# A change to a kernel

A Trainium2 kernel in Tile. Each change is traced through the code before it is run; then its result is given, and at the end why.

## The inputs

From the reference program:

~~~python
D_MODEL = 1024
BATCH = 1
SEQ = 1024
DEPTH = 2
N_MEM = 256
XA_HEADS = 4
XA_HEAD_DIM = D_MODEL // XA_HEADS
GM_CHUNK = 128
GM_INNER = D_MODEL
GM_GROUPS = 8
GM_GROUP_DIM = GM_INNER // GM_GROUPS
RW_HEAD_DIM = 64
RW_HEADS = D_MODEL // RW_HEAD_DIM
RW_DECAY_LORA = max(32, int(round(1.8 * D_MODEL ** 0.5 / 32)) * 32)
RW_AAA_LORA = max(32, int(round(1.8 * D_MODEL ** 0.5 / 32)) * 32)
RW_MV_LORA = max(32, int(round(1.3 * D_MODEL ** 0.5 / 32)) * 32)
RW_GATE_LORA = max(32, int(round(0.6 * D_MODEL ** 0.8 / 32)) * 32)
RW_GN_EPS = 64e-5
NORM_EPS = 1e-12
D_FF = -(-8 * D_MODEL // (3 * 256)) * 256
RMS_EPS = 1e-6
LN_EPS = 1e-5
kernel_name = "gmlp_rwkv7_interleaved_memxattn_sandwich"
_first_inputs = setup_inputs
_narrow_inputs = setup_inputs
~~~

The reference program's inputs, by name, type and shape:

~~~text
x: float32 [1, 1024, 1024]
mem: float32 [1, 256, 1024]
norm_gains: float32 [2, 6, 1024]
mem_norm_gains: float32 [2, 1024]
xa_wq: float32 [2, 1024, 1024]
xa_wkv: float32 [2, 1024, 2048]
xa_wo: float32 [2, 1024, 1024]
ffn_w_in: float32 [2, 1024, 5632]
ffn_w_out: float32 [2, 2816, 1024]
gm_w_in: float32 [1, 1024, 2048]
gm_b_in: float32 [1, 2048]
gm_ln_g: float32 [1, 1024]
gm_ln_b: float32 [1, 1024]
gm_w_s: float32 [1, 8, 128, 128]
gm_b_s: float32 [1, 8, 128]
gm_w_out: float32 [1, 1024, 1024]
rw_mix: float32 [1, 6, 1024]
rw_w_rkv: float32 [1, 3, 1024, 1024]
rw_w0: float32 [1, 1024]
rw_w1: float32 [1, 1024, 64]
rw_w2: float32 [1, 64, 1024]
rw_a0: float32 [1, 1024]
rw_a1: float32 [1, 1024, 64]
rw_a2: float32 [1, 64, 1024]
rw_g1: float32 [1, 1024, 160]
rw_g2: float32 [1, 160, 1024]
rw_k_k: float32 [1, 1024]
rw_k_a: float32 [1, 1024]
rw_r_k: float32 [1, 16, 64]
rw_ln_g: float32 [1, 1024]
rw_ln_b: float32 [1, 1024]
rw_w_o: float32 [1, 1024, 1024]
rw_v0: float32 [0, 1024]
rw_v1: float32 [0, 1024, 32]
rw_v2: float32 [0, 32, 1024]
~~~

## The kernel

This version passes the check below. Parts that the changes do not touch are left out, as marked.

~~~python
from contextlib import ExitStack
import concourse.bass as bass
import concourse.tile as tile
from concourse import mybir
from concourse.masks import make_identity
F32 = mybir.dt.float32
F32R = mybir.dt.float32r
BF16 = mybir.dt.bfloat16
AF = mybir.ActivationFunctionType
ALU = mybir.AluOpType
AX = mybir.AxisListType
PSUM = bass.MemoryType.PSUM
P = 128
S = 1024
D = 1024
KD = D // P
NT = S // P
D_FF = 2816
RMS_EPS = 1e-6
LN_EPS = 1e-5
class Trunk:
    def __init__(self, tc, ctx, I):
        self.tc, self.nc, self.I = tc, tc.nc, I
# ... lines 24 to 36 stand in the diff
        ep = self.main.enter_context
        self.wr = ep(self.tc.tile_pool(name="wr", bufs=wr))
        self.wp = ep(self.tc.tile_pool(name="wp", bufs=wp))
        self.t4 = ep(self.tc.tile_pool(name="t4", bufs=t4))
# ... lines 41 to 46 stand in the diff
        return self.A.tile([P, D], F32R, name="a", tag="a")
    def bank(self):
        return self.ps.tile([P, 512], F32, name="ps", tag="ps")
    def small(self, n=1):
# ... lines 51 to 59 stand in the diff
    def wsplit(self, dma_pairs):
        nc = self.nc
        raw = self.wr.tile([P, D], F32, name="wr", tag="wr")
        for dst, src in dma_pairs(raw):
            nc.sync.dma_start(dst, src)
        hi = self.wp.tile([P, D], F32R, name="wh", tag="wh")
        lo = self.wp.tile([P, D], F32R, name="wl", tag="wl")
        self.split(hi, lo, raw)
        return hi, lo
    def wcols(self, w, c0):
        def f(raw):
            return [(raw.rearrange("p (k c) -> p k c", k=KD),
                     w[:, c0:c0 + P].rearrange("(k p) c -> p k c", p=P))]
        hi, lo = self.wsplit(f)
        return hi.rearrange("p (k c) -> p k c", k=KD), lo.rearrange("p (k c) -> p k c", k=KD)
    def wrows(self, w, r0, c0=0):
        return self.wsplit(lambda raw: [(raw, w[r0:r0 + P, c0:c0 + D])])
    def mm3(self, out, ah, al, bh, bl, start, stop):
        nc = self.nc
        nc.tensor.matmul(out, lhsT=ah, rhs=bh, start=start, stop=False)
        nc.tensor.matmul(out, lhsT=ah, rhs=bl, start=False, stop=False)
        nc.tensor.matmul(out, lhsT=al, rhs=bh, start=False, stop=stop)
    def wrows2(self, w, r0, c0):
        def f(raw):
            return [(raw.rearrange("p (k c) -> p k c", k=2),
# ... lines 85 to 99 stand in the diff
                wh, wl = self.wrows2(w, kk * 2 * P, c0 + c * 512)
                for k2 in range(2):
                    k = 2 * kk + k2
# ... lines 103 to 108 stand in the diff
        out = []
        for _ in range(2):
            tl = [self.a32r() for _ in range(KD // 2)]
            out.append([tl[k // 2][:, (k % 2) * 512:(k % 2) * 512 + 512] for k in range(KD)])
        return out
    def rstd(self, ss, scale, eps):
        nc = self.nc
        n = ss.shape[1]
        v = self.small(n)
        nc.vector.tensor_scalar(v, ss, scale, eps, op0=ALU.mult, op1=ALU.add)
        s = self.small(n)
        nc.scalar.activation(s, v, AF.Sqrt)
        r = self.small(n)
        nc.vector.reciprocal(r, s)
        t = self.small(n)
        nc.vector.tensor_mul(t, r, r)
        nc.vector.tensor_mul(t, t, v)
        nc.vector.tensor_scalar(t, t, -0.5, 1.5, op0=ALU.mult, op1=ALU.add)
# ... lines 127 to 227 stand in the diff
                    for i, (hh, hl, (wh, wl)) in enumerate(group):
                        self.mm3(ps, hh[:, ts_], hl[:, ts_], wh[:, cs], wl[:, cs], i == 0, i == size - 1)
                    if first:
# ... lines 231 to 238 stand in the diff
        rows = self.tmp()
        at = 0
        for a in parts:
            nc.sync.dma_start(rows[at:at + a.shape[0], 0:P], a)
            at += a.shape[0]
        ps = self.bank()
        nc.tensor.transpose(ps[:, :n], rows[:n, 0:P], self.ident[:n, :n])
# ... lines 246 to 252 stand in the diff
        nc.sync.dma_start(wsv, w_s.rearrange("g t s -> t g s"))
        nc.gpsimd.affine_select(out=wsv, in_=wsv, pattern=[[0, KD], [-1, P]], base=0, channel_multiplier=1,
                                compare_op=ALU.is_ge, fill=0.0)
        wt = self.tmp()
        wth, wtl = self.a32r(), self.a32r()
# ... lines 258 to 268 left out
        for j in range(2):
            ps = self.bank()
            for i in range(4):
                gs = slice((4 * j + i) * P, (4 * j + i + 1) * P)
                nc.tensor.matmul(ps[:, i * P:(i + 1) * P], lhsT=lb[:, gs], rhs=wt[:, gs], start=True, stop=True)
            js = slice(j * 512, j * 512 + 512)
# ... lines 275 to 335 stand in the diff
            ps = self.bank()
            for i in range(2):
                k = 2 * j + i
                for t in range(2):
                    nc.tensor.transpose(ps[:, i * 256 + t * P:i * 256 + (t + 1) * P], ms[t][:, k * P:(k + 1) * P], self.ident)
# ... lines 341 to 356 stand in the diff
            for mt in range(2):
                a = slice(mt * P, (mt + 1) * P)
# ... lines 359 to 437 stand in the diff
        for k in range(KD):
            self.nc.gpsimd.memset(sel[0:64, k, 2 * k:2 * k + 1], 1.0)
            self.nc.gpsimd.memset(sel[64:128, k, 2 * k + 1:2 * k + 2], 1.0)
        return sel
    def rwkv_consts(self, pool):
# ... lines 443 to 456 left out
        nc.gpsimd.affine_select(out=self.sel2, in_=self.sel2, pattern=[[1, P]], base=0, channel_multiplier=-64, compare_op=ALU.is_ge, fill=0.0)
        nc.gpsimd.affine_select(out=self.sel2, in_=self.sel2, pattern=[[-1, P]], base=63, channel_multiplier=64, compare_op=ALU.is_ge, fill=0.0)
# ... lines 459 to 473 stand in the diff
            t = self.tmp()
            for k2 in range(2):
                k = 2 * kk + k2
                c = t[:, k2 * 512:k2 * 512 + 512]
                nc.scalar.activation(c, hF[k][:, lo:lo + 512], AF.Copy, scale=omm[:, k:k + 1])
                s = 1 if half == 0 else 0
                nc.vector.scalar_tensor_tensor(out=c[:, s:], in0=hF[k][:, lo + s - 1:lo + 511], scalar=mix[:, k:k + 1],
                                               in1=c[:, s:], op0=ALU.mult, op1=ALU.add)
            k = 2 * kk
            for k2 in range(2):
                self.split(xh[k + k2], xl[k + k2], t[:, k2 * 512:k2 * 512 + 512])
        return xh, xl
# ... lines 486 to 491 left out
        raw = self.wr.tile([P, D], F32, name="wr", tag="wr")
        for dst, src in f(raw):
            nc.sync.dma_start(dst, src)
        hi = self.wp.tile([P, D], F32R, name="wh", tag="wh")
        lo = self.wp.tile([P, D], F32R, name="wl", tag="wl")
# ... lines 497 to 500 left out
        raw = self.wr.tile([P, D], F32, name="wr", tag="wr")
# ... lines 502 to 507 left out
    def lora_mid(self, xT, w, n, reps, c0, func, half, hi, lo):
        nc = self.nc
        ps = self.bank()
        m = reps * n
        xh, xl = xT
        for k in range(KD):
            self.mm3(ps[0:m, :], w[0][:, k, 0:m], w[1][:, k, 0:m], xh[k], xl[k], k == 0, k == KD - 1)
        sl = slice(half * 512, half * 512 + 512)
        t = self.tmp()
        if func is None:
            nc.scalar.copy(t[0:m, 0:512], ps[0:m, :])
        else:
# ... lines 520 to 545 stand in the diff
            nc.vector.tensor_scalar_max(v[0:16, sl], ssb[half][0:16, :], 1e-24)
        nc.scalar.activation(s[0:16, :], v[0:16, :], AF.Sqrt)
        nc.vector.reciprocal(r[0:16, :], s[0:16, :])
# ... lines 549 to 553 left out
        def lora(name, i, w1, w2, func, b):
# ... lines 555 to 561 stand in the diff
                o = self.tmp()
                for half in range(2):
                    sl = slice(half * 512, half * 512 + 512)
                    ps = self.bank()
                    nc.tensor.matmul(ps, lhsT=st[:, ms], rhs=th[:, sl], start=True, stop=False)
                    nc.tensor.matmul(ps, lhsT=st[0:64, ms], rhs=tl[0:64, sl], start=False, stop=True)
# ... lines 568 to 579 stand in the diff
        wA = self.lora_in(W["g1"], 0, P, 1)
# ... lines 581 to 587 stand in the diff
        st = self.lora_stack(W["g2"], P, 32)
        for m in range(KD):
            ms = slice(m * P, (m + 1) * P)
            o = self.tmp()
            for half in range(2):
                sl = slice(half * 512, half * 512 + 512)
                ps = self.bank()
                self.mm3(ps, g2h[:, ms], g2l[:, ms], gh[:, sl], gl[:, sl], True, False)
                nc.tensor.matmul(ps, lhsT=st[0:64, ms], rhs=gh2[0:64, sl], start=False, stop=False)
                nc.tensor.matmul(ps, lhsT=st[0:32, ms], rhs=gl2[0:32, sl], start=False, stop=True)
# ... lines 598 to 604 stand in the diff
            if c == 0:
                vs[t] = self.a32()
            nc.scalar.copy(vs[t][:, c * 512:c * 512 + 512], ps)
            if c == 1:
# ... lines 609 to 615 stand in the diff
        sl = slice(half * 512, half * 512 + 512)
# ... lines 617 to 633 left out
        nc.scalar.activation(ee, L, AF.Exp, scale=-kdec)
        nc.scalar.activation(ei, L, AF.Exp, scale=kdec)
        T["D"] = R["D"].tile([P, 9], F32, name="D", tag="D")
        nc.vector.tensor_mul(T["D"][:, 0:7], ck(ee)[:, 0:7, 63], em[:, 1:8])
        nc.vector.tensor_copy(T["D"][:, 7:8], ck(ee)[:, 7, 63:64])
        nc.vector.tensor_copy(T["D"][:, 8:9], em[:, 0:1])
        kkn, km = tt(), tt()
        ps = self.bank()
        nc.tensor.matmul(ps, lhsT=self.sel2, rhs=rnp, start=True, stop=True)
# ... lines 643 to 683 left out
        for pi, T in enumerate(Ts):
# ... lines 685 to 705 left out
        X = R["inv"].tile([64, 32, 32], F32, name="invX", tag="invP", bufs=1)
# ... lines 707 to 713 left out
        for pi, T in enumerate(Ts):
# ... lines 715 to 754 left out
    def rwkv_chunks(self, R, Ts, ps_, half, states):
# ... lines 756 to 765 left out
        for c in range(8):
            for pi, p in enumerate(ps_):
                T = Ts[pi]
# ... lines 769 to 809 left out
    def rwkv_post(self, R, T, p, half, d, C):
        nc = self.nc
        sl = slice(half * 512, half * 512 + 512)
# ... lines 813 to 822 left out
        ss = self.small(8)
# ... lines 824 to 826 left out
        ps = self.bank()
        for t in range(4):
            nc.tensor.transpose(ps[:, t * P:(t + 1) * P], yc[:, t * P:(t + 1) * P], self.ident)
        nc.scalar.activation(z, ps, AF.Identity, scale=C["ln_g"][:, p:p + 1], bias=C["ln_b"][:, p:p + 1])
        vt, bo = ld("vt"), ld("bo")
        nc.sync.dma_start(vt.rearrange("p (t c) -> p t c", t=4), d["v"][sl, p * P:(p + 1) * P].rearrange("(t p) c -> p t c", p=P))
        nc.sync.dma_start(bo, d["bo"][p, :, sl])
        pv = self.bank()
        for t in range(4):
            nc.tensor.transpose(pv[:, t * P:(t + 1) * P], vt[:, t * P:(t + 1) * P], self.ident)
        nc.vector.tensor_mul(bo, bo, pv)
        nc.gpsimd.tensor_add(z, z, bo)
        g = ld("g")
# ... lines 840 to 848 stand in the diff
        states = {}
        with ExitStack() as ctx:
            def pool(n, bufs):
                R[n] = ctx.enter_context(self.tc.tile_pool(name="r" + n, bufs=bufs))
            for n, bufs in (("ld", 5), ("tt", 5), ("inv", 1), ("D", 8)):
                pool(n, bufs)
            self.rwkv_consts(ctx.enter_context(self.tc.tile_pool(name="rconst", bufs=1)))
            def solve(ps_, half):
                Ts = [self.rwkv_prep(R, p, half, d, C) for p in ps_]
# ... lines 858 to 864 stand in the diff
            for i, (ps_, half) in enumerate(batches):
                Ts, DZ = nxt
                self.rwkv_merge(R, Ts, DZ)
# ... lines 868 to 876 left out
        zc = []
        for half in range(2):
            xh, xl = self.chunks()
            for kk in range(KD // 2):
                t = self.tmp()
                nc.sync.dma_start(t.rearrange("p (k t) -> p k t", k=2),
                                  d["z"][2 * kk:2 * kk + 2, :, half * 512:half * 512 + 512].rearrange("k p t -> p k t"))
# ... lines 884 to 890 stand in the diff
        for i, n in enumerate(("w0", "a0", "k_k", "k_a", "r_k", "ln_g", "ln_b")):
            C[n] = cols[:, 48 + 8 * i:56 + 8 * i]
        C["omm"] = self.const.tile([P, 48], F32, name="omm")
        nc.vector.tensor_scalar(C["omm"], C["mix"], -1.0, 1.0, op0=ALU.mult, op1=ALU.add)
        C["omka"] = self.const.tile([P, KD], F32, name="omka")
        nc.vector.tensor_scalar(C["omka"], C["k_a"], -1.0, 1.0, op0=ALU.mult, op1=ALU.add)
        return C
def trunk(tc, ctx, I, out):
    T = Trunk(tc, ctx, I)
    ng = I["norm_gains"]
    rows = lambda a: a.rearrange("(m p) -> m p", p=P)
    cols = T.params([rows(I["gm_b_in"][0][:D]), rows(I["gm_ln_g"][0]), I["rw_mix"][0].rearrange("i (m p) -> (i m) p", p=P)]
                    + [rows(I["rw_" + n][0]) for n in ("w0", "a0", "k_k", "k_a")]
                    + [rows(I["rw_r_k"][0].rearrange("h n -> (h n)"))]
                    + [rows(I["rw_" + n][0]) for n in ("ln_g", "ln_b")])
    C = T.rwkv_params(cols[:, 16:])
    W = {"rkv": I["rw_w_rkv"][0], "o": I["rw_w_o"][0]}
    for n in ("w1", "w2", "a1", "a2", "g1", "g2"):
        W[n] = I["rw_" + n][0]
    xs = [I["x"][0]] + [T.dram([S, D]) for _ in range(5)] + [out[0]]
    gains = [ng[i, j] for i in range(2) for j in range(6)] + [None]
    def mk(n):
        def f():
# ... lines 914 to 929 stand in the diff
        "rw_mix", "rw_w_rkv", "rw_w0", "rw_w1", "rw_w2", "rw_a0", "rw_a1", "rw_a2", "rw_g1", "rw_g2",
# ... lines 931 to 936 left out
    arrays, I = {}, {}
# ... lines 938 to 940 left out
        I[name] = nc.dram_tensor(f"in_{name}", a.shape, mybir.dt.from_np(a.dtype), kind="ExternalInput").ap()
# ... lines 942 to 946 left out
~~~

## The check

Each version is built for the chip and then run in the instruction-level simulator with its race detector on. The run must end, and the outputs must be finite and agree with the reference within bounds. A version can fail by a data race, a semaphore race, a deadlock, NaN or inf, wrong values, a read of memory that it has not written, or a refusal by the build. The simulator fills memory that was never written with NaN and refuses most reads of bytes that still belong to an earlier tile. Tile gives a tile its slot at its first write; tiles of one tag take their slots in the order in which the code first writes them, while other ready work may be reordered; a deadlock over slots is found when the kernel is built.

## Change 1, to the kernel above

~~~diff
--- before.py
+++ after.py
@@ -24,13 +24,15 @@
         nc = self.nc
         ep = ctx.enter_context
         self.const = ep(tc.tile_pool(name="const", bufs=1))
-        self.sm = ep(tc.tile_pool(name="sm", bufs=16))
+        self.sm = ep(tc.tile_pool(name="sm", bufs=20))
         self.ps = ep(tc.tile_pool(name="ps", bufs=8, space=PSUM))
         self.A = ep(tc.tile_pool(name="A", bufs=32))
         self.ident = self.const.tile([P, P], F32, name="ident")
         make_identity(nc, self.ident)
+        self.junk = self.const.tile([P, 512], BF16, name="junk")
         self.ndram = 0
         self.fp32_in = False
+        self.tasks = []
         self.open_main(3, 5, 4)
     def open_main(self, wr, wp, t4):
         self.main = ExitStack()
@@ -41,6 +43,25 @@
         self.gb = ep(self.tc.tile_pool(name="gb", bufs=2))
     def close_main(self):
         self.main.close()
+    def later(self, task):
+        self.tasks.append(task)
+    def tick(self, n=1):
+        for _ in range(n):
+            if self.tasks:
+                try:
+                    next(self.tasks[0])
+                except StopIteration:
+                    self.tasks.pop(0)
+    def drain(self):
+        while self.tasks:
+            self.tick()
+    def x(self, half):
+        while half not in self.xT:
+            assert self.tasks
+            self.tick()
+        return self.xT[half]
+    def order(self, n, lead):
+        return [(m, 0) for m in range(lead)] + [(m, 1) for m in range(lead)] + [(m, h) for m in range(lead, n) for h in range(2)]
     def a32(self):
         return self.A.tile([P, D], F32, name="a", tag="a")
     def a32r(self):
@@ -51,9 +72,9 @@
         return self.sm.tile([P, n], F32, name="sm", tag="sm")
     def tmp(self):
         return self.t4.tile([P, D], F32, name="t4", tag="t4")
-    def dram(self, shape):
+    def dram(self, shape, dtype=F32):
         self.ndram += 1
-        return self.tc.dram_tile(shape, F32, name=f"scr{self.ndram}")
+        return self.tc.dram_tile(shape, dtype, name=f"scr{self.ndram}")
     def split(self, hi, lo, src):
         self.nc.scalar.copy(hi, src)
         self.nc.vector.tensor_sub(lo, src, hi)
@@ -85,15 +106,17 @@
                      w[r0:r0 + 2 * P, c0:c0 + 512].rearrange("(k p) c -> p k c", p=P))]
         hi, lo = self.wsplit(f)
         return hi.rearrange("p (k c) -> p k c", k=2), lo.rearrange("p (k c) -> p k c", k=2)
-    def proj_cols(self, w, xT, half):
+    def proj_cols(self, w, xT, n=512):
         ps = self.bank()
         wh, wl = w
-        xh, xl = xT[half]
+        xh, xl = xT
         for k in range(KD):
-            self.mm3(ps, wh[:, k, :], wl[:, k, :], xh[k], xl[k], k == 0, k == KD - 1)
+            self.mm3(ps[:, :n], wh[:, k, :], wl[:, k, :], xh[k], xl[k], k == 0, k == KD - 1)
+            if k % 4 == 3:
+                self.tick()
         return ps
-    def rows_pass(self, xT, half, w, c0, evac):
-        xh, xl = xT[half]
+    def rows_pass(self, xT, half, w, c0, evac, rate=1):
+        xh, xl = xT
         for c in range(2):
             banks = [self.bank() for _ in range(4)]
             for kk in range(KD // 2):
@@ -103,6 +126,7 @@
                     for t in range(4):
                         ts_ = slice(t * P, (t + 1) * P)
                         self.mm3(banks[t], xh[k][:, ts_], xl[k][:, ts_], wh[:, k2, :], wl[:, k2, :], k == 0, k == KD - 1)
+                    self.tick(rate)
             for t in range(4):
                 evac(c, half * 4 + t, banks[t])
     def chunks(self):
@@ -127,101 +151,140 @@
         o = self.small(n)
         nc.vector.tensor_mul(o, r, t)
         return o
-    def sumsq(self, src, junk):
-        ss = self.small()
-        self.nc.scalar.activation(junk, src, AF.Square, accum_out=ss)
-        return ss
     def gain_bc(self, row):
         g = self.gb.tile([P, D], F32, name="gb", tag="gb")
         self.nc.sync.dma_start(g, row.partition_broadcast(P))
         return g
-    def feed(self, t, x, g, xs=None, junk=None):
-        xs = self.a32() if xs is None else xs
-        r = self.rstd(self.sumsq(x, xs if junk is None else junk), 1.0 / D, RMS_EPS)
-        self.nc.vector.scalar_tensor_tensor(out=xs, in0=x, scalar=r, in1=g, op0=ALU.mult, op1=ALU.mult)
-        self.pend.append(xs)
-        if len(self.pend) == 4:
-            if self.fp32_in:
-                if not self.xT:
-                    self.xT = [self.a32() for _ in range(KD)]
-                    self.rwkv_in(self.pend, 0, self.xT)
-                else:
-                    self.rwkv_in(self.pend, 1, self.xT)
-            else:
-                self.xT.append(self.transposed(self.pend))
-            self.pend = []
-    def transposed(self, xs):
-        nc = self.nc
-        xh, xl = self.chunks()
+    def sumsq(self, ss, src):
+        for c in range(2):
+            self.nc.scalar.activation(self.junk, src[:, c * 512:c * 512 + 512], AF.Square, accum_out=ss[:, c:c + 1])
+    def sums(self, n):
+        s = self.small(2 * n)
+        return s, s.rearrange("p (c n) -> p c n", c=2)
+    def rstd2(self, s, n, scale, eps):
+        self.nc.vector.tensor_add(s[:, 0:n], s[:, 0:n], s[:, n:2 * n])
+        return self.rstd(s[:, 0:n], scale, eps)
+    def turn(self, half, xs):
+        nc = self.nc
+        if self.fp32_in:
+            if not self.hF:
+                self.hF = [self.a32() for _ in range(KD)]
+            out = self.hF
+        else:
+            out = self.chunks()
         for k in range(KD):
             ps = self.bank()
             for t in (3, 2, 1, 0):
                 nc.tensor.transpose(ps[:, t * P:(t + 1) * P], xs[t][:, k * P:(k + 1) * P], self.ident)
-            self.split(xh[k], xl[k], ps)
-        return xh, xl
+            if self.fp32_in:
+                nc.scalar.copy(out[k][:, half * 512:half * 512 + 512], ps)
+            else:
+                self.split(out[0][k], out[1][k], ps)
+            yield
+        self.xT[half] = out
     def start(self, x, g):
-        self.pend, self.xT = [], []
-        for t in range(NT):
-            a = self.tmp()
-            self.nc.sync.dma_start(a, x[t * P:(t + 1) * P, :])
-            self.feed(t, a, g)
-        return self.xT
+        self.xT = {}
+        def task(half):
+            nc = self.nc
+            xs = []
+            s, s3 = self.sums(4)
+            for i in range(4):
+                t = half * 4 + i
+                a = self.a32()
+                nc.sync.dma_start(a, x[t * P:(t + 1) * P, :])
+                xs.append(a)
+            yield
+            for i in range(4):
+                self.sumsq(s3[:, :, i], xs[i])
+            yield
+            r = self.rstd2(s, 4, 1.0 / D, RMS_EPS)
+            for i in range(4):
+                nc.vector.scalar_tensor_tensor(out=xs[i], in0=xs[i], scalar=r[:, i:i + 1], in1=g, op0=ALU.mult, op1=ALU.mult)
+            yield
+            yield from self.turn(half, xs)
+        for half in range(2):
+            self.later(task(half))
     def closer(self, gpost_row, xin, xout, gpre_row):
         nc = self.nc
         gpost = self.gain_bc(gpost_row)
         gpre = None if gpre_row is None else self.gain_bc(gpre_row)
-        self.pend, self.xT = [], []
-        def close(t, h):
-            rows = slice(t * P, (t + 1) * P)
-            xr = self.tmp()
-            nc.sync.dma_start(xr, xin[rows, :])
-            xs = self.a32()
-            r = self.rstd(self.sumsq(h, xs), 1.0 / D, RMS_EPS)
-            nc.vector.scalar_tensor_tensor(out=h, in0=h, scalar=r, in1=gpost, op0=ALU.mult, op1=ALU.mult)
-            nc.gpsimd.tensor_add(xr, xr, h)
-            nc.sync.dma_start(xout[rows, :], xr)
-            if gpre is not None:
-                self.feed(t, xr, gpre, xs, h)
+        self.xT, self.hF = {}, []
+        fp32_in = self.fp32_in
+        def close(tiles, hs, s):
+            n = len(tiles)
+            xr = []
+            for t in tiles:
+                xr.append(self.tmp())
+                nc.sync.dma_start(xr[-1], xin[t * P:(t + 1) * P, :])
+            yield
+            r = self.rstd2(s, n, 1.0 / D, RMS_EPS)
+            yield
+            s, s3 = self.sums(n)
+            for i, t in enumerate(tiles):
+                nc.vector.scalar_tensor_tensor(out=xr[i], in0=hs[i], scalar=r[:, i:i + 1], in1=xr[i], op0=ALU.mult, op1=ALU.add)
+                nc.sync.dma_start(xout[t * P:(t + 1) * P, :], xr[i])
+                if gpre is not None:
+                    self.sumsq(s3[:, :, i], xr[i])
+                yield
+            if gpre is None:
+                return
+            r = self.rstd2(s, n, 1.0 / D, RMS_EPS)
+            yield
+            for i in range(n):
+                nc.vector.scalar_tensor_tensor(out=hs[i], in0=xr[i], scalar=r[:, i:i + 1], in1=gpre, op0=ALU.mult, op1=ALU.mult)
+            yield
+            self.fp32_in = fp32_in
+            yield from self.turn(tiles[0] // 4, hs)
+        close.gpost, close.follow = gpost, gpre is not None
         return close
-    def out_rows(self, xT, w, close):
-        hs = {}
-        def evac(c, t, ps):
-            if c == 0:
-                hs[t] = self.a32()
-            self.nc.scalar.copy(hs[t][:, c * 512:c * 512 + 512], ps)
-            if c == 1:
-                close(t, hs.pop(t))
+    def out_rows(self, xT, w, close, rate=1):
+        nc = self.nc
         for half in range(2):
-            self.rows_pass(xT, half, w, 0, evac)
-    def ffn(self, w_in, w_out, xT, mk_close):
+            hs = []
+            s, s3 = self.sums(4)
+            def evac(c, t, ps):
+                i = t % 4
+                if c == 0:
+                    hs.append(self.a32())
+                cs = slice(c * 512, c * 512 + 512)
+                nc.scalar.activation(self.junk, ps, AF.Square, accum_out=s3[:, c:c + 1, i])
+                nc.vector.tensor_mul(hs[i][:, cs], ps, close.gpost[:, cs])
+            self.rows_pass(xT(half), half, w, 0, evac, rate)
+            self.later(close(range(half * 4, half * 4 + 4), hs, s))
+    def ffn(self, w_in, w_out, mk_close):
         nc = self.nc
         y = None
         sizes = [2] * 9 + [4]
-        m = 0
+        m0 = 0
         for gi, size in enumerate(sizes):
-            group = []
-            for _ in range(size):
-                wg = self.wcols(w_in, m * P)
-                wu = self.wcols(w_in, D_FF + m * P)
-                hf = self.tmp()
-                hh, hl = self.a32r(), self.a32r()
-                for half in range(2):
-                    sl = slice(half * 512, half * 512 + 512)
-                    pg = self.proj_cols(wg, xT, half)
-                    pu = self.proj_cols(wu, xT, half)
-                    nc.scalar.activation(hf[:, sl], pg, AF.Silu)
-                    nc.vector.tensor_mul(hf[:, sl], hf[:, sl], pu)
-                self.split(hh, hl, hf)
-                group.append((hh, hl, m))
-                m += 1
-            group = [(hh, hl, self.wrows(w_out, mm * P)) for hh, hl, mm in group]
             first, last = gi == 0, gi == len(sizes) - 1
+            group, ws, hf = [], [], []
+            for m, half in self.order(size, size if first else 0):
+                if half == 0:
+                    ws.append((self.wcols(w_in, (m0 + m) * P), self.wcols(w_in, D_FF + (m0 + m) * P)))
+                    hf.append(self.tmp())
+                    group.append((self.a32r(), self.a32r()))
+                sl = slice(half * 512, half * 512 + 512)
+                pg = self.proj_cols(ws[m][0], self.x(half))
+                pu = self.proj_cols(ws[m][1], self.x(half))
+                h = hf[m][:, sl]
+                nc.scalar.activation(h, pg, AF.Silu)
+                nc.vector.tensor_mul(h, h, pu)
+                if first:
+                    self.split(group[m][0][:, sl], group[m][1][:, sl], h)
+                elif half == 1:
+                    self.split(*group[m], hf[m])
+            group = [(hh, hl, self.wrows(w_out, (m0 + m) * P)) for m, (hh, hl) in enumerate(group)]
+            m0 += size
             if first:
                 y = [self.a32() for _ in range(NT)]
             if last:
                 close = mk_close()
+                n = 4 if close.follow else 1
             for t in range(NT):
                 ts_ = slice(t * P, (t + 1) * P)
+                if last and t % n == 0:
+                    s, s3 = self.sums(n)
                 for c in range(2):
                     cs = slice(c * 512, c * 512 + 512)
                     ps = self.bank()
@@ -231,8 +294,12 @@
                         nc.vector.tensor_copy(y[t][:, cs], ps)
                     else:
                         nc.vector.tensor_add(y[t][:, cs], ps, y[t][:, cs])
-                if last:
-                    close(t, y[t])
+                    if last:
+                        nc.scalar.activation(self.junk, y[t][:, cs], AF.Square, accum_out=s3[:, c:c + 1, t % n])
+                        nc.vector.tensor_mul(y[t][:, cs], y[t][:, cs], close.gpost[:, cs])
+                    self.tick()
+                if last and t % n == n - 1:
+                    self.later(close(range(t - n + 1, t + 1), y[t - n + 1:t + 1], s))
     def params(self, parts):
         nc = self.nc
         n = sum(a.shape[0] for a in parts)
@@ -246,7 +313,7 @@
         out = self.const.tile([P, n], F32, name="pcol")
         nc.vector.tensor_copy(out, ps[:, :n])
         return out
-    def gmlp(self, w_in, b_in, ln_b, w_s, b_s, w_out, bu, lng, xT, mk_close):
+    def gmlp(self, w_in, b_in, ln_b, w_s, b_s, w_out, bu, lng, mk_close):
         nc = self.nc
         ws = self.tmp()
         wsv = ws.rearrange("t (g s) -> t g s", g=KD)
@@ -275,61 +342,73 @@
             nc.vector.tensor_add(q[:, js], ps, bs[:, js])
         bv = self.gain_bc(b_in[D:])
         mixed = [self.a32() for _ in range(KD)]
-        vs = {}
-        def evac(c, t, ps):
-            cs = slice(c * 512, c * 512 + 512)
-            if c == 0:
-                vs[t] = self.tmp()
-            v = vs[t]
-            nc.vector.tensor_add(v[:, cs], ps, bv[:, cs])
-            if c == 0:
-                return
-            del vs[t]
-            s = self.small()
-            nc.scalar.activation(v, v, AF.Gelu, accum_out=s)
-            nm = self.small()
+        def gate(half, vs):
+            s = self.small(4)
+            for i in range(4):
+                nc.scalar.activation(vs[i], vs[i], AF.Gelu, accum_out=s[:, i:i + 1])
+                yield
+            nm = self.small(4)
             nc.vector.tensor_scalar_mul(nm, s, -1.0 / D)
-            ss = self.small()
-            vh, vl = self.a32r(), self.a32r()
-            nc.scalar.activation(vh, v, AF.Square, bias=nm, accum_out=ss)
-            r = self.rstd(ss, 1.0 / D, LN_EPS)
-            nc.vector.tensor_scalar(v, v, nm, r, op0=ALU.add, op1=ALU.mult)
-            self.split(vh, vl, v)
-            ts_ = slice(t * P, (t + 1) * P)
-            for j in range(2):
-                pm = self.bank()
-                for i in range(4):
-                    g = 4 * j + i
-                    gs = slice(g * P, (g + 1) * P)
-                    self.mm3(pm[:, i * P:(i + 1) * P], vh[:, gs], vl[:, gs], wth[:, gs], wtl[:, gs], True, True)
-                for i in range(4):
-                    g = 4 * j + i
-                    nc.vector.scalar_tensor_tensor(out=mixed[g][:, ts_], in0=pm[:, i * P:(i + 1) * P], scalar=lng[:, g:g + 1],
-                                                   in1=q[:, g * P:(g + 1) * P], op0=ALU.mult, op1=ALU.add)
+            ss, ss3 = self.sums(4)
+            for i in range(4):
+                for c in range(2):
+                    nc.scalar.activation(self.junk, vs[i][:, c * 512:c * 512 + 512], AF.Square, bias=nm[:, i:i + 1],
+                                         accum_out=ss3[:, c:c + 1, i])
+            yield
+            r = self.rstd2(ss, 4, 1.0 / D, LN_EPS)
+            yield
+            for i in range(4):
+                nc.vector.tensor_scalar(vs[i], vs[i], nm[:, i:i + 1], r[:, i:i + 1], op0=ALU.add, op1=ALU.mult)
+                vh, vl = self.a32r(), self.a32r()
+                self.split(vh, vl, vs[i])
+                yield
+                ts_ = slice((half * 4 + i) * P, (half * 4 + i + 1) * P)
+                for j in range(2):
+                    pm = self.bank()
+                    for g4 in range(4):
+                        gs = slice((4 * j + g4) * P, (4 * j + g4 + 1) * P)
+                        self.mm3(pm[:, g4 * P:(g4 + 1) * P], vh[:, gs], vl[:, gs], wth[:, gs], wtl[:, gs], True, True)
+                    for g4 in range(4):
+                        g = 4 * j + g4
+                        nc.vector.scalar_tensor_tensor(out=mixed[g][:, ts_], in0=pm[:, g4 * P:(g4 + 1) * P], scalar=lng[:, g:g + 1],
+                                                       in1=q[:, g * P:(g + 1) * P], op0=ALU.mult, op1=ALU.add)
+                    yield
         for half in range(2):
-            self.rows_pass(xT, half, w_in, D, evac)
+            vs = []
+            def evac(c, t, ps):
+                cs = slice(c * 512, c * 512 + 512)
+                if c == 0:
+                    vs.append(self.tmp())
+                nc.vector.tensor_add(vs[t % 4][:, cs], ps, bv[:, cs])
+            self.rows_pass(self.x(half), half, w_in, D, evac)
+            self.later(gate(half, vs))
         prod = [self.chunks(), self.chunks()]
-        for m in range(KD):
-            w = self.wcols(w_in, m * P)
-            hf = self.tmp()
-            for half in range(2):
-                sl = slice(half * 512, half * 512 + 512)
-                ps = self.proj_cols(w, xT, half)
-                nc.scalar.activation(hf[:, sl], ps, AF.Gelu, bias=bu[:, m:m + 1])
-                nc.vector.tensor_mul(hf[:, sl], hf[:, sl], mixed[m][:, sl])
-                ph, pl = prod[half]
-                self.split(ph[m], pl[m], hf[:, sl])
-        self.out_rows(prod, w_out, mk_close())
+        ws = []
+        for m, half in self.order(KD, 4):
+            if half == 0:
+                ws.append(self.wcols(w_in, m * P))
+            elif m == 0:
+                self.drain()
+            hf = self.tmp()[:, :512]
+            ps = self.proj_cols(ws[m], self.x(half))
+            nc.scalar.activation(hf, ps, AF.Gelu, bias=bu[:, m:m + 1])
+            nc.vector.tensor_mul(hf, hf, mixed[m][:, half * 512:half * 512 + 512])
+            ph, pl = prod[half]
+            self.split(ph[m], pl[m], hf)
+        self.out_rows(lambda half: prod[half], w_out, mk_close())
     def mem_kv(self, mem, g_row, wkv):
         nc = self.nc
         gm = self.gain_bc(g_row)
         ms = []
+        s, s3 = self.sums(2)
         for t in range(2):
             a = self.tmp()
             nc.sync.dma_start(a, mem[t * P:(t + 1) * P, :])
-            r = self.rstd(self.sumsq(a, self.tmp()), 1.0 / D, RMS_EPS)
-            nc.vector.scalar_tensor_tensor(out=a, in0=a, scalar=r, in1=gm, op0=ALU.mult, op1=ALU.mult)
+            self.sumsq(s3[:, :, t], a)
             ms.append(a)
+        r = self.rstd2(s, 2, 1.0 / D, RMS_EPS)
+        for t in range(2):
+            nc.vector.scalar_tensor_tensor(out=ms[t], in0=ms[t], scalar=r[:, t:t + 1], in1=gm, op0=ALU.mult, op1=ALU.mult)
         mh = [self.a32r() for _ in range(2)]
         ml = [self.a32r() for _ in range(2)]
         for j in range(4):
@@ -341,16 +420,14 @@
             js = slice((j % 2) * 512, (j % 2) * 512 + 512)
             self.split(mh[j // 2][:, js], ml[j // 2][:, js], ps)
         mk = lambda tl, k: tl[k // 4][:, (k % 4) * 256:(k % 4) * 256 + 256]
-        kv = self.dram([4, P, 2, 512])
+        kv = self.dram([4, P, 2, 1024])
         for h in range(4):
-            kt = self.tmp()
+            kt = self.t4.tile([P, 2, 512], F32R, name="t4", tag="t4")
             for dt in range(2):
-                wh, wl = self.wcols(wkv, (2 * h + dt) * P)
-                ps = self.bank()
-                for k in range(KD):
-                    self.mm3(ps[:, :256], wh[:, k, :], wl[:, k, :], mk(mh, k), mk(ml, k), k == 0, k == KD - 1)
-                nc.scalar.copy(kt[:, dt * 256:dt * 256 + 256], ps[:, :256])
-            nc.sync.dma_start(kv[h, :, 0, :], kt[:, 0:512])
+                ps = self.proj_cols(self.wcols(wkv, (2 * h + dt) * P), [[mk(x, k) for k in range(KD)] for x in (mh, ml)], 256)
+                ds = slice(dt * 256, dt * 256 + 256)
+                self.split(kt[:, 0, ds], kt[:, 1, ds], ps[:, :256])
+            nc.gpsimd.dma_start(kv[h, :, :, 0:512], kt)
         banks = [[self.bank() for _ in range(2)] for _ in range(2)]
         for k in range(KD):
             wh, wl = self.wrows(wkv, k * P, D)
@@ -359,79 +436,105 @@
                 for c in range(2):
                     cs = slice(c * 512, c * 512 + 512)
                     self.mm3(banks[mt][c], mk(mh, k)[:, a], mk(ml, k)[:, a], wh[:, cs], wl[:, cs], k == 0, k == KD - 1)
+            self.tick()
         for mt in range(2):
-            vt = self.tmp()
+            vt = [self.t4.tile([P, 4, 256], F32R, name="t4", tag="t4") for _ in range(2)]
             for c in range(2):
-                nc.scalar.copy(vt[:, c * 512:c * 512 + 512], banks[mt][c])
-            nc.sync.dma_start(kv[:, :, 1, mt * 256:mt * 256 + 256].rearrange("h p d -> p h d"), vt.rearrange("p (h d) -> p h d", h=4))
+                self.split(*[v[:, 2 * c:2 * c + 2, :].rearrange("p h d -> p (h d)") for v in vt], banks[mt][c])
+            for i in range(2):
+                nc.gpsimd.dma_start(kv[:, :, i, 512 + mt * 256:512 + mt * 256 + 256].rearrange("h p d -> p h d"), vt[i])
         return kv
-    def xattn(self, kv, wq, wo, xT, mk_close):
-        nc = self.nc
-        q = []
-        for m in range(KD):
-            w = self.wcols(wq, m * P)
-            qm = self.a32()
-            for half in range(2):
-                ps = self.proj_cols(w, xT, half)
-                nc.scalar.copy(qm[:, half * 512:half * 512 + 512], ps)
-            q.append(qm)
-        o = [None, None]
+    def xattn(self, kv, wq, wo, mk_close):
+        nc = self.nc
+        q, ws = [], []
+        for m, half in self.order(KD, 4):
+            if half == 0:
+                ws.append(self.wcols(wq, m * P))
+                q.append(self.a32())
+            ps = self.proj_cols(ws[m], self.x(half))
+            nc.scalar.copy(q[m][:, half * 512:half * 512 + 512], ps)
+        self.drain()
         oc = [[[], []], [[], []]]
         scale = 1.0 / 16.0
-        for h in range(4):
-            kvr = self.tmp()
-            nc.sync.dma_start(kvr, kv[h].rearrange("p a n -> p (a n)"))
+        def load(half, h):
             kvh, kvl = self.a32r(), self.a32r()
-            self.split(kvh, kvl, kvr)
-            qs = []
+            nc.gpsimd.dma_start(kvh, kv[h, :, 0])
+            nc.gpsimd.dma_start(kvl, kv[h, :, 1])
+            qh, ql = self.a32r(), self.a32r()
             for dt in range(2):
-                a, b = self.a32r(), self.a32r()
-                self.split(a, b, q[2 * h + dt])
-                qs.append((a, b))
-            for half in range(2):
-                pth, ptl = self.a32r(), self.a32r()
-                pv = [x.rearrange("p (m t) -> p m t", m=2) for x in (pth, ptl)]
-                pw = self.tmp()
-                for tp in range(2):
-                    ps = self.bank()
-                    for i in range(2):
-                        t = half * 4 + tp * 2 + i
-                        ts_ = slice(t * P, (t + 1) * P)
-                        for dt in range(2):
-                            self.mm3(ps[:, i * 256:i * 256 + 256], qs[dt][0][:, ts_], qs[dt][1][:, ts_],
-                                     kvh[:, dt * 256:dt * 256 + 256], kvl[:, dt * 256:dt * 256 + 256], dt == 0, dt == 1)
-                    mx = self.small(2)
-                    nc.vector.tensor_reduce(mx, ps.rearrange("p (i m) -> p i m", i=2), axis=AX.X, op=ALU.max)
-                    nm = self.small(2)
-                    nc.vector.tensor_scalar_mul(nm, mx, -scale)
-                    p = pw[:, tp * 512:tp * 512 + 512]
-                    sm = self.small(2)
-                    for i in range(2):
-                        nc.scalar.activation(p[:, i * 256:i * 256 + 256], ps[:, i * 256:i * 256 + 256], AF.Exp,
-                                             bias=nm[:, i:i + 1], scale=scale, accum_out=sm[:, i:i + 1])
-                    rs = self.small(2)
-                    nc.vector.reciprocal(rs, sm)
-                    for i in range(2):
-                        nc.vector.tensor_scalar_mul(p[:, i * 256:i * 256 + 256], p[:, i * 256:i * 256 + 256], rs[:, i:i + 1])
-                    pt = self.bank()
-                    for mc in range(2):
-                        for i in range(2):
-                            nc.tensor.transpose(pt[:, mc * 256 + i * P:mc * 256 + (i + 1) * P],
-                                                p[:, i * 256 + mc * P:i * 256 + (mc + 1) * P], self.ident)
-                    ptv = pt.rearrange("p (m t) -> p m t", m=2)
-                    ds = slice(tp * 256, tp * 256 + 256)
-                    self.split(pv[0][:, :, ds], pv[1][:, :, ds], ptv)
-                oh, ol = self.a32r(), self.a32r()
+                ds = slice(dt * 512, dt * 512 + 512)
+                self.split(qh[:, ds], ql[:, ds], q[2 * h + dt][:, half * 512:half * 512 + 512])
+            return {"kv": (kvh, kvl), "q": (qh, ql)}
+        def scores(T, tp):
+            kvh, kvl = T["kv"]
+            qh, ql = T["q"]
+            if tp == 0:
+                T["p"] = self.tmp()
+            ps = self.bank()
+            for i in range(2):
                 for dt in range(2):
-                    po = self.bank()
-                    for mc in range(2):
-                        v0 = 512 + mc * 256 + dt * P
-                        self.mm3(po, kvh[:, v0:v0 + P], kvl[:, v0:v0 + P], pv[0][:, mc, :], pv[1][:, mc, :], mc == 0, mc == 1)
-                    ds = slice(dt * 512, dt * 512 + 512)
-                    self.split(oh[:, ds], ol[:, ds], po)
-                    oc[half][0].append(oh[:, ds])
-                    oc[half][1].append(ol[:, ds])
-        self.out_rows(oc, wo, mk_close())
+                    ts_ = slice(dt * 512 + (tp * 2 + i) * P, dt * 512 + (tp * 2 + i + 1) * P)
+                    ms = slice(dt * 256, dt * 256 + 256)
+                    self.mm3(ps[:, i * 256:i * 256 + 256], qh[:, ts_], ql[:, ts_], kvh[:, ms], kvl[:, ms], dt == 0, dt == 1)
+            mx, nm, sm, rs = [self.small(2) for _ in range(4)]
+            nc.vector.tensor_reduce(mx, ps.rearrange("p (i m) -> p i m", i=2), axis=AX.X, op=ALU.max)
+            nc.vector.tensor_scalar_mul(nm, mx, -scale)
+            p = T["p"][:, tp * 512:tp * 512 + 512]
+            for i in range(2):
+                nc.scalar.activation(p[:, i * 256:i * 256 + 256], ps[:, i * 256:i * 256 + 256], AF.Exp,
+                                     bias=nm[:, i:i + 1], scale=scale, accum_out=sm[:, i:i + 1])
+            nc.vector.reciprocal(rs, sm)
+            p3 = p.rearrange("p (i m) -> p i m", i=2)
+            nc.gpsimd.tensor_mul(p3, p3, rs.rearrange("p (i o) -> p i o", o=1).broadcast_to([P, 2, 256]))
+        def turn(T, tp):
+            if tp == 0:
+                T["pt"] = [self.a32r().rearrange("p (m t) -> p m t", m=2) for _ in range(2)]
+            p = T["p"][:, tp * 512:tp * 512 + 512]
+            pt = self.bank()
+            for mc in range(2):
+                for i in range(2):
+                    nc.tensor.transpose(pt[:, mc * 256 + i * P:mc * 256 + (i + 1) * P],
+                                        p[:, i * 256 + mc * P:i * 256 + (mc + 1) * P], self.ident)
+            ds = slice(tp * 256, tp * 256 + 256)
+            self.split(T["pt"][0][:, :, ds], T["pt"][1][:, :, ds], pt.rearrange("p (m t) -> p m t", m=2))
+        def attend(T, half, dt):
+            kvh, kvl = T["kv"]
+            if dt == 0:
+                T["o"] = [self.a32r() for _ in range(2)]
+            po = self.bank()
+            for mc in range(2):
+                v0 = 512 + mc * 256 + dt * P
+                self.mm3(po, kvh[:, v0:v0 + P], kvl[:, v0:v0 + P], T["pt"][0][:, mc, :], T["pt"][1][:, mc, :], mc == 0, mc == 1)
+            ds = slice(dt * 512, dt * 512 + 512)
+            oh, ol = [x[:, ds] for x in T["o"]]
+            self.split(oh, ol, po)
+            oc[half][0].append(oh)
+            oc[half][1].append(ol)
+        def heads(half):
+            Ts = [load(half, 0)]
+            for i in range(6):
+                if i + 1 < 4:
+                    Ts.append(load(half, i + 1))
+                for j in range(2):
+                    if i < 4:
+                        scores(Ts[i], j)
+                        yield
+                    if 2 <= i:
+                        attend(Ts[i - 2], half, j)
+                        yield
+                    if 1 <= i < 5:
+                        turn(Ts[i - 1], j)
+                        yield
+                if i >= 2:
+                    Ts[i - 2] = None
+        for _ in heads(0):
+            pass
+        self.later(heads(1))
+        def xT(half):
+            if half == 1:
+                self.drain()
+            return oc[half]
+        self.out_rows(xT, wo, mk_close(), 2)
     def to_heads(self):
         sel = self.a32()[:, 0:KD * 16].rearrange("p (k m) -> p k m", k=KD)
         self.nc.gpsimd.memset(sel, 0.0)
@@ -459,15 +562,9 @@
         self.chunk_on = pool.tile([P, 512], BF16, name="chunk_on")
         nc.gpsimd.memset(self.chunk_on, 1.0)
         nc.gpsimd.memset(self.chunk_on.rearrange("p (c t) -> p c t", t=64)[:, :, 0:1], 0.0)
-    def rwkv_in(self, xs, half, hF):
-        nc = self.nc
-        for k in range(KD):
-            ps = self.bank()
-            for t in (3, 2, 1, 0):
-                nc.tensor.transpose(ps[:, t * P:(t + 1) * P], xs[t][:, k * P:(k + 1) * P], self.ident)
-            nc.scalar.copy(hF[k][:, half * 512:half * 512 + 512], ps)
-    def shifted(self, hF, half, mix, omm):
-        nc = self.nc
+    def shifted(self, half, mix, omm):
+        nc = self.nc
+        hF = self.x(half)
         xh, xl = self.chunks()
         lo = half * 512
         for kk in range(KD // 2):
@@ -520,26 +617,27 @@
             nc.scalar.activation(t[0:m, 0:512], ps[0:m, :], func)
         nc.scalar.copy(hi[0:m, sl], t[0:m, 0:512])
         nc.vector.tensor_sub(lo[0:n, sl], t[0:n, 0:512], hi[0:n, sl])
-    def rwkv_project(self, W, C, hF):
+    def rwkv_project(self, W, C):
         nc = self.nc
         d = {n: self.dram([KD, P, S]) for n in ("k", "r", "sig", "a", "g", "bo", "z")}
         d["v"] = self.dram([S, D])
         d["rn"] = self.dram([16, S])
         mix = lambda i: (C["mix"][:, i * KD:(i + 1) * KD], C["omm"][:, i * KD:(i + 1) * KD])
-        xT = [self.shifted(hF, half, *mix(1)) for half in range(2)]
+        xT = [self.shifted(0, *mix(1))]
         ssb = [self.bank() for _ in range(2)]
         to_head = self.to_heads()
-        for m in range(KD):
-            w = self.wcols(W["rkv"][1], m * P)
+        ws = []
+        for m, half in self.order(KD, 4):
+            if half == 0:
+                ws.append(self.wcols(W["rkv"][1], m * P))
+            elif m == 0:
+                xT.append(self.shifted(1, *mix(1)))
             kt = self.tmp()
-            k2 = self.tmp()
-            for half in range(2):
-                sl = slice(half * 512, half * 512 + 512)
-                ps = self.proj_cols(w, xT, half)
-                nc.scalar.copy(kt[:, sl], ps)
-                nc.scalar.activation(k2[:, sl], ps, AF.Square, scale=C["k_k"][:, m:m + 1])
-                nc.tensor.matmul(ssb[half][0:16, :], lhsT=to_head[:, m, :], rhs=k2[:, sl], start=m == 0, stop=m == KD - 1)
-            nc.sync.dma_start(d["k"][m], kt)
+            ps = self.proj_cols(ws[m], xT[half])
+            nc.scalar.copy(kt[:, :512], ps)
+            nc.scalar.activation(kt[:, 512:], ps, AF.Square, scale=C["k_k"][:, m:m + 1])
+            nc.tensor.matmul(ssb[half][0:16, :], lhsT=to_head[:, m, :], rhs=kt[:, 512:], start=m == 0, stop=m == KD - 1)
+            nc.sync.dma_start(d["k"][m, :, half * 512:half * 512 + 512], kt[:, :512])
         v, s, r = self.tmp(), self.tmp(), self.tmp()
         for half in range(2):
             sl = slice(half * 512, half * 512 + 512)
@@ -555,7 +653,7 @@
             w = self.lora_in(W[w1], 0, 64, 2)
             th, tl = self.a32r(), self.a32r()
             for half in range(2):
-                self.lora_mid(self.shifted(hF, half, *mix(i)), w, 64, 2, 0, func, half, th, tl)
+                self.lora_mid(self.shifted(half, *mix(i)), w, 64, 2, 0, func, half, th, tl)
             st = self.lora_stack(W[w2], 0, 64)
             for m in range(KD):
                 ms = slice(m * P, (m + 1) * P)
@@ -568,12 +666,12 @@
                     nc.scalar.activation(o[:, sl], ps, AF.Sigmoid, bias=C[b][:, m:m + 1])
                 nc.sync.dma_start(d[name][m], o)
         lora("sig", 3, "w1", "w2", AF.Tanh, "w0")
-        xT = [self.shifted(hF, half, *mix(0)) for half in range(2)]
+        xT = [self.shifted(half, *mix(0)) for half in range(2)]
         for m in range(KD):
             w = self.wcols(W["rkv"][0], m * P)
             rt = self.tmp()
             for half in range(2):
-                ps = self.proj_cols(w, xT, half)
+                ps = self.proj_cols(w, xT[half])
                 nc.scalar.copy(rt[:, half * 512:half * 512 + 512], ps)
             nc.sync.dma_start(d["r"][m], rt)
         lora("a", 4, "a1", "a2", None, "a0")
@@ -581,7 +679,7 @@
         wB = self.lora_in(W["g1"], P, 32, 2)
         gh, gl, gh2, gl2 = [self.a32r() for _ in range(4)]
         for half in range(2):
-            xT1 = self.shifted(hF, half, *mix(5))
+            xT1 = self.shifted(half, *mix(5))
             self.lora_mid(xT1, wA, P, 1, 0, AF.Sigmoid, half, gh, gl)
             self.lora_mid(xT1, wB, 32, 2, 0, AF.Sigmoid, half, gh2, gl2)
         g2h, g2l = self.wrows(W["g2"], 0)
@@ -598,7 +696,7 @@
                 nc.scalar.copy(o[:, sl], ps)
             nc.sync.dma_start(d["g"][m], o)
         return d
-    def rwkv_values(self, W, C, hF, d):
+    def rwkv_values(self, W, C, d):
         nc = self.nc
         vs = {}
         def evac(c, t, ps):
@@ -609,7 +707,7 @@
                 nc.sync.dma_start(d["v"][t * P:(t + 1) * P, :], vs.pop(t))
         mix, omm = C["mix"][:, 2 * KD:3 * KD], C["omm"][:, 2 * KD:3 * KD]
         for half in range(2):
-            self.rows_pass([None] * half + [self.shifted(hF, half, mix, omm)], half, W["rkv"][2], 0, evac)
+            self.rows_pass(self.shifted(half, mix, omm), half, W["rkv"][2], 0, evac)
     def rwkv_prep(self, R, p, half, d, C):
         nc = self.nc
         T = {}
@@ -840,9 +938,9 @@
         nc.sync.dma_start(g, d["g"][p, :, sl])
         nc.gpsimd.tensor_mul(z, z, g)
         nc.sync.dma_start(d["z"][p, :, sl], z)
-    def rwkv(self, W, C, hF, filler, mk_close):
-        nc = self.nc
-        d = self.rwkv_project(W, C, hF)
+    def rwkv(self, W, C, filler, mk_close):
+        nc = self.nc
+        d = self.rwkv_project(W, C)
         self.close_main()
         batches = [(ps_, half) for half in range(2) for ps_ in ((0, 1, 2, 3), (4, 5, 6, 7))]
         R = {}
@@ -858,7 +956,7 @@
                 return Ts, self.rwkv_solve(R, Ts)
             nxt = solve(*batches[0])
             self.open_main(2, 3, 2)
-            self.rwkv_values(W, C, hF, d)
+            self.rwkv_values(W, C, d)
             self.close_main()
             for n, bufs in (("z", 2), ("x1", 1), ("st", 1), ("uv", 4)):
                 pool(n, bufs)
@@ -884,7 +982,7 @@
                 for k2 in range(2):
                     self.split(xh[2 * kk + k2], xl[2 * kk + k2], t[:, k2 * 512:k2 * 512 + 512])
             zc.append((xh, xl))
-        self.out_rows(zc, W["o"], mk_close())
+        self.out_rows(lambda half: zc[half], W["o"], mk_close())
     def rwkv_params(self, cols):
         nc = self.nc
         C = {"mix": cols[:, 0:48]}
@@ -914,16 +1012,17 @@
             T.fp32_in = n == 2
             return T.closer(gains[2 * n + 1], xs[n], xs[n + 1], gains[2 * n + 2])
         return f
+    T.start(xs[0], T.gain_bc(gains[0]))
     kvs = [T.mem_kv(I["mem"][0], I["mem_norm_gains"][0], I["xa_wkv"][0])]
-    T.start(xs[0], T.gain_bc(gains[0]))
     for i in range(2):
         if i == 0:
             T.gmlp(I["gm_w_in"][0], I["gm_b_in"][0], I["gm_ln_b"][0], I["gm_w_s"][0], I["gm_b_s"][0], I["gm_w_out"][0],
-                   cols[:, 0:8], cols[:, 8:16], T.xT, mk(0))
+                   cols[:, 0:8], cols[:, 8:16], mk(0))
         else:
-            T.rwkv(W, C, T.xT, lambda: kvs.append(T.mem_kv(I["mem"][0], I["mem_norm_gains"][1], I["xa_wkv"][1])), mk(3))
-        T.xattn(kvs[i], I["xa_wq"][i], I["xa_wo"][i], T.xT, mk(3 * i + 1))
-        T.ffn(I["ffn_w_in"][i], I["ffn_w_out"][i], T.xT, mk(3 * i + 2))
+            T.rwkv(W, C, lambda: kvs.append(T.mem_kv(I["mem"][0], I["mem_norm_gains"][1], I["xa_wkv"][1])), mk(3))
+        T.xattn(kvs[i], I["xa_wq"][i], I["xa_wo"][i], mk(3 * i + 1))
+        T.ffn(I["ffn_w_in"][i], I["ffn_w_out"][i], mk(3 * i + 2))
+    T.drain()
     T.close_main()
 _INS = ["x", "mem", "norm_gains", "mem_norm_gains", "xa_wq", "xa_wkv", "xa_wo", "ffn_w_in", "ffn_w_out",
         "gm_w_in", "gm_b_in", "gm_ln_g", "gm_ln_b", "gm_w_s", "gm_b_s", "gm_w_out",
~~~

### Trace

1. The diff in order.
 - Constructor: `sm` goes from 16 to 20 slots. A const tile `junk` (512 bf16) and a list `self.tasks` are added.
 - `later`, `tick`, `drain`, `x`, `order`: generators are advanced while other code is being emitted.
 - `proj_cols` ticks at k=3 and k=7. `rows_pass` ticks once per k (`rate`).
 - `sumsq`, `sums`, `rstd2`, `turn`, `start`, `closer`, `out_rows`: statistics are batched in `sm` tiles, and closing work is deferred.
 - `ffn`: a deferred close and a half-major first group.
 - `gmlp`: a deferred `gate`, four `t4` tiles per half as `vs`, `hf` as a `t4` tile per (m, half), and products in `A` tiles.
 - `mem_kv`, `xattn`: kv is stored pre-split and loaded with gpsimd DMAs; heads become a generator.
 - `rwkv_*`: `hF` is replaced by `self.x(half)`, and `kt` holds both the copy and the square.
 - `trunk`: `start` moves before `mem_kv`, and there is a final `drain`.

2. Space. Main pools: A 32×4096 = 131072, wr 12288, wp 2 tags×5×4096 = 40960, t4 16384, gb 8192. These total 208896. Small ones: sm 20×32 = 640, ident 512, junk 1024, pcol 120×4 = 480, omm 192, omka 32. The total is 211776, against about 208 KiB = 212992. The printed tiles fit.

3. Statistics layout. `s.rearrange("p (c n) -> p c n", c=2)` is c-major, and `rstd2` adds `s[:, 0:n]` to `s[:, n:2 * n]`. For n=4, `s3[:, 1:2, 2]` is column 6, which pairs with column 2. All columns are written before the add. `junk` is written by ScalarE only, and the sums are fp32. This agrees.

4. kv layout. K hi and lo go to `kv[h, :, :, 0:512]`, V to column 512+mt*256. `load` fetches `kv[h, :, 0]` and `kv[h, :, 1]`, and `attend` reads v0 = 512+mc*256+dt*128, which matches. The load casts F32 to F32R; the Trainium skill's DMA page allows a casting DMA only from GpSimd, and the load is issued as `nc.gpsimd.dma_start(kvh, ...)`. Legal.

5. Are the start tasks finished in time? Each has 3 yields plus 8 in `turn`, so 12 ticks with the end; two need 24. `mem_kv` gives 8 `proj_cols` × 2 = 16, plus 8 from the V loop, so 24. Both are finished, and `x` would force them anyway.

6. Does `mixed` get written before `hf` is multiplied by it? `gate` yields 4 (Gelu) + 1 (Square) + 1 (rstd) + 4×3 = 18 times. `rows_pass` for half 1 gives 2×4×2 = 16 ticks, taking gate(0) through the split of its last tile. The `proj_cols` of (m=0, half 0) gives ticks 17 and 18, which emit j=0 and j=1 of the last tile. The multiply by `mixed[0][:, 0:512]` is emitted after that. The write precedes the read, with no tick to spare.

7. Slots of `t4` during `rows_pass` of half 1. The pool has four, from `self.open_main(3, 5, 4)`. Half 0's `vs` fill all four. At the c=0 evacuation gate(0) has done 8 steps, so only its tile 0 is past its last read (step 7). Half 1's second `vs` tile must wait for step 10, emitted later. Is that a cycle? Step 10 needs `nm`, `r` and two new `A` tiles. No `A` tile is first written by the pass itself, so nothing in `A` order that depends on the blocked tile sits between. Banks: three blocked banks, four of c=1 and one or two `pm` fit the eight. Step 10 is ready work and may go ahead, so this wait resolves. By tick 16 all of half 0's `vs` have had their last read.

8. Slots of `t4` at the first `hf`. After `rows_pass` of half 1, `vs` of half 1 holds tiles 0 to 3, which are all four slots. Their later readers are in gate(1), queued only then by `self.later(gate(half, vs))`, behind gate(0). In order(8, 4) the first trip is (0, 0):
 - `hf = self.tmp()[:, :512]`
 - `proj_cols` gives two ticks, both taken by gate(0) (step 6), so gate(1) has not started.
 - `nc.scalar.activation(hf, ps, AF.Gelu, ...)` is `hf`'s first write and needs a fifth slot.
 So it must wait until some half-1 `vs[i]` is released.

9. Can that release happen while `hf` is blocked, as in step 7? The last accesses of `vs[0]` are in gate(1): `vh, vl = self.a32r(), self.a32r()` and `self.split(vh, vl, vs[i])`, which first writes two tiles of tag `a`. Where do these stand in the order of tag `a`? Continue the ticks:
 - (1,0): gate(0) ends, then gate(1) step 1.
 - (2,0): steps 2 and 3.
 - (3,0): steps 4 and 5.
 - (0,1): `self.drain()` runs steps 6 to 18; step 7 holds the split of `vs[0]`.
 Before that, trip (0,0) has emitted `self.split(ph[m], pl[m], hf)`. `ph[0]` and `pl[0]` come from `chunks()`, whose tiles are `a32r()`, also tag `a`, with their first writes here. So tag `a` orders these tiles ahead of gate(1)'s `vh` and `vl`.

10. The chain: `hf` of (0,0) waits for the slot of a half-1 `vs` tile. That tile's release waits for its split into `vh`. `vh`'s first write waits, by tag order, for the first write of prod's `ph[0]` tile. That write reads `hf` of (0,0). The cycle closes. Tiles 1 to 3 give no way out, since their splits come later still. Reordering on the engines does not help: no ready instruction outside the cycle releases a `t4` slot, because every earlier `t4` tile is already dead and the four live ones belong to gate(1). Unlike step 7, here an `A` first write that depends on the blocked tile does stand in between.

11. Could the unseen setup lines (258-268) change this? They precede `rows_pass` and can only hold further tiles, not free these four. The pool size is printed, and a 512-column slice still takes a whole slot.

12. Remaining places, briefly. In `rwkv_project`, `x(1)` empties the task list before `close_main`. In `xattn`, `drain` precedes the half-1 output. `closer` resets `xT` only after the uses in `gmlp`, `xattn` and `ffn`. In `scores`, the GpSimd multiply has only SBUF operands. None of these gives an earlier failure.

13. Weighing. The cycle over `t4` and `a` in `gmlp` does not depend on timing; it follows from emission order, and is met when slots are assigned at build. No illegal operand was found that would be refused sooner. The forecast is a slot deadlock found while building.

Verdict before the run: it deadlocks (chance of passing: 7 in 100).

### Result

The version deadlocked.

~~~text
DeadlockException: Deadlock detected!
Tile gb_3911 (needed by I-3912, InstDMACopy from kernel.py::156) is waiting for a slot of tag 'gb' (without tag= or offset=, a tile's tag is its name) of pool 'gb' (bufs=2); all of that tag's slots are held by gb_2287, gb_2289.
Tile wh_2091 (needed by I-2093, InstTensorCopy from kernel.py::79) is waiting for a slot of tag 'wh' (without tag= or offset=, a tile's tag is its name) of pool 'wp' (bufs=5); all of that tag's slots are held by wh_1542, wh_1612, wh_1650, wh_1688, wh_2025.
Tile t4_1546 (needed by I-1606, InstActivation from kernel.py::394) is waiting for a slot of tag 't4' (without tag= or offset=, a tile's tag is its name) of pool 't4' (bufs=4); all of that tag's slots are held by t4_1288, t4_1290, t4_1292, t4_1294.
Tile wr_2296 (needed by I-2297, InstDMACopy from kernel.py::85) is waiting for a slot of tag 'wr' (without tag= or offset=, a tile's tag is its name) of pool 'wr' (bufs=3); all of that tag's slots are held by wr_2089, wr_2155, wr_2221.
If the tiles on a line above must be live at the same time, raise bufs= for their tag or give some of them another tag.
  line 1042, in kernel: with tile.TileContext(nc, schedule_with_timeline_sim=True) as tc, ExitStack() as ctx:
~~~

## Trying a fix

Steps 8 to 10 found it: t4_1546 is `hf` of trip (0,0), needed by I-1606, the `AF.Gelu` activation at line 394. t4_1288, t4_1290, t4_1292 and t4_1294 are half 1's `vs`, all four slots. gate(1) must be emitted before `prod`.

~~~diff
--- before.py
+++ after.py
@@ -383,4 +383,5 @@
             self.rows_pass(self.x(half), half, w_in, D, evac)
             self.later(gate(half, vs))
+        self.drain()
         prod = [self.chunks(), self.chunks()]
         ws = []
@@ -388,6 +389,4 @@
             if half == 0:
                 ws.append(self.wcols(w_in, m * P))
-            elif m == 0:
-                self.drain()
             hf = self.tmp()[:, :512]
             ps = self.proj_cols(ws[m], self.x(half))
~~~

Every `vh` and `vl` now precedes `prod` in tag `a`, so `vs` is released before `hf` needs a slot. Tag `a` holds xT 16, `mixed` 8, `wth`, `wtl` and likely `q`: 27 of 32, enough for gate pairs. At (6,1) `pl` waits for half 0's xT, released by (7,0) without an `a` write. Later `xr` tiles in `t4` release without `a` first writes. Unseen phases remain the risk, but a pass is likelier. Chance of passing: 80 in 100.

The patched version passed the check.

The run confirms that the patch cures the deadlock for the check; the patched version was not run on a chip. It gives up the emission of gate(1)'s steps 1 to 5, and of gate(0)'s steps 17 and 18, among the projections of (0,0) to (3,0). The 16 ticks of gate(0) in half 1's pass stay. "`gate(1)` must be emitted before `prod`" is too strong: `chunks()` takes no slot, so before `prod`'s first writes suffices. The forecast's "likely `q`" guesses at a left-out line.

## Why change 1 failed

The deciding rule is in the check's text: a slot is given at the first write, and tiles of one tag are first written in code order. A wait for a slot therefore resolves while the accesses that free it need nothing that waits on the blocked tile, directly, through the order of any tag or in another way. Before the change, `evac` emitted each tile's whole gate inside the pass, ahead of any `hf` and of `prod`'s first writes.

On a chip. The build stops while the instructions are being ordered, so no program exists and nothing reaches a chip.

The trace in hindsight. The cause was reached. Steps 8 to 10 decided it, and the holders of `t4` confirm step 8. The recount agrees for gate's 18 yields, the pass's 16 ticks, `mem_kv`'s 24, gate(1) at step 5 before the drain, and 211776 bytes.

Step 6 is false in "with no tick to spare": `mixed[0]` is written by the j=0 part, so tick 17 completes its first 512 columns, and the multiply comes after tick 18.

Step 7 is false in "Banks: three blocked banks, four of c=1 and one or two `pm` fit the eight": with two `pm` the sum is nine, so that closing holds for one at a time. The waiting tile in the message is `hf`'s, not a `vs`, which fits step 7's conclusion.

Step 11 rests partly on left-out lines; the four printed holders settle it. The `a` link in step 9 is not named by the message but follows from the stated order rule, and the patched version, which reverses that order, passed.

To carry over. When a change defers work into generators, list for each full tag whose later-emitted readers free its slots, then check whether those readers need the first write of a tile, of this tag or another, that stands in its tag's order behind the blocked tile or behind a first write depending on it.
